# A change to a kernel

A Trainium2 kernel in raw Bass. Each change is traced through the code before it is run; then its result is given, and at the end why.

## The inputs

From the reference program:

~~~python
D_MODEL = 1024
BATCH = 1
SEQ = 256
DEPTH = 1
DEC_BATCH = 1
DEC_SEQ = 1024
PAST_LEN = 256
GRID_W = 64
EPS = 1e-6
D_FOURIER = 256
N_FOURIER_GROUPS = 4
D_FOURIER_GROUP = D_FOURIER // N_FOURIER_GROUPS
D_CONV = 256
CONV_WIDTH = 31
D_MLSTM = 512
N_HEADS_M = 4
HEAD_DIM_M = D_MLSTM // N_HEADS_M
N_DIRS = 2
CHUNK = 128
N_GATES = 2 * N_DIRS * N_HEADS_M
D_MIX = D_FOURIER + D_CONV + D_MLSTM
D_IN_PROJ = D_FOURIER + 2 * D_CONV + 4 * D_MLSTM + N_GATES
N_EXPERTS = 16
N_EXPERT_GROUPS = 4
EXPERTS_PER_GROUP = N_EXPERTS // N_EXPERT_GROUPS
TOP_K = 2
D_EXPERT = 256
N_MOD = 6
kernel_name = 'hybrid_fnet_conformer_mlstm_moe_diffusion_step'
~~~

The reference program's inputs, by name, type and shape:

~~~text
x_prompt: float32 [1, 256, 1024]
x_sample: float32 [1, 1024, 1024]
state_C: float32 [1, 1, 2, 4, 128, 128]
state_n: float32 [1, 1, 2, 4, 128]
state_m: float32 [1, 1, 2, 4]
c: float32 [1, 1024]
c_ctx: float32 [1024]
w_ada: float32 [1, 1024, 6144]
b_ada: float32 [1, 6144]
norm1_g: float32 [1, 1024]
norm2_g: float32 [1, 1024]
w_in: float32 [1, 1024, 2832]
w_fnet: float32 [1, 256, 256]
w_dw: float32 [1, 31, 256]
b_dw: float32 [1, 256]
conv_ln_g: float32 [1, 256]
conv_ln_b: float32 [1, 256]
w_pw: float32 [1, 256, 256]
b_gate: float32 [1, 16]
g_mh: float32 [1, 512]
w_out: float32 [1, 1024, 1024]
w_router: float32 [1024, 16]
b_router: float32 [16]
w_exp_gate: float32 [1, 16, 1024, 256]
w_exp_up: float32 [1, 16, 1024, 256]
w_exp_down: float32 [1, 16, 256, 1024]
final_g: float32 [1024]
~~~

## The kernel

This version passes the check below. Parts that the changes do not touch are left out, as marked.

~~~python
import numpy as np
import concourse.bass as bass
from concourse import mybir
from contextlib import ExitStack
F32 = mybir.dt.float32
F32R = mybir.dt.float32r
I32 = mybir.dt.int32
BF16 = mybir.dt.bfloat16
U32 = mybir.dt.uint32
ALU = mybir.AluOpType
ACT = mybir.ActivationFunctionType
AX = mybir.AxisListType
P = 128
D = 1024
KD = D // P
TP, TS = 256, 1024
T = TP + TS
NT = T // P
PT_TILES = TP // P
HT = T // 2
HTILES = NT // 2
GW = HT // 2
NH, HD = 4, 128
NE, NGRP, EPG = 16, 4, 4
FE = 256
# ... lines 26 to 29 left out
XA, CA, GT, QQ, KK, OO = 0, 2, 4, 6, 10, 14
NSLOT = 18
NADA = 48
ADA_FIRST = 16
ROWG = 36
NBLK = 36
# ... lines 36 to 47 left out
def program(nc, a, o):
# ... lines 49 to 63 left out
    with nc.sbuf_tensor("slot_parts", [P, NSLOT * T], F32R) as slot_parts:
        aTl = slot_parts[:, 19 * D:19 * D + 2 * FE].rearrange("p (b j t) -> p b j t", b=2, j=2)
    RB = sbuf("RB", [P, NSLOT * T])
    with nc.sbuf_tensor("row_of_slot", [P, 5 * D], F32R) as row_of_slot:
# ... lines 68 to 70 left out
        aTh = row_of_slot[:, xl0 + 2 * SK * P:xl0 + 2 * SK * P + 2 * FE].rearrange("p (b j t) -> p b j t", b=2, j=2)
# ... lines 72 to 103 left out
    PT = RB[:, :].rearrange("p (h s t) -> p h s t", h=2, s=NSLOT)
# ... lines 105 to 109 left out
    def xtile(t):
        h, i = divmod(t, HTILES)
        base = (h * NSLOT + (10 if h == 0 else 0)) * HT + i * D
        return RB[:, base:base + D]
    def xntile(t):
        h, i = divmod(t, HTILES)
        base = (h * NSLOT + (0 if h == 0 else 8)) * HT + i * D
        return RB[:, base:base + D]
# ... lines 118 to 126 left out
    possel = RB[0:16, 8 * HT:8 * HT + (HTILES - PT_TILES) * P].rearrange("r (i p) -> r i p", p=P)
    posb = (NSLOT + 16) * HT
    postab = RB[0:16, posb:posb + 512]
    poscol = RB[:, posb + 512:posb + 1024]
    SPAN0 = HT - TP
    HEAD = SPAN0 - PAD
    va = HTILES * NH * (HD + 1)
    uhead = RC[:, va:va + 2 * (PAD + SPAN0)].rearrange("p (j t) -> p j t", j=2)
    ub = (NSLOT + OO) * HT
    urest = RB[:, ub:ub + 2 * (3 * PAD + HT)].rearrange("p (j t) -> p j t", j=2)
    psum = ctx.enter_context(nc.psum_tensor("psum", [P, 8, 512], F32))
# ... lines 138 to 168 left out
    rowD = RB[0:ROWG, GT * HT:(GT + 2) * HT]
    rowE = RC[0:ROWG, va:va + T]
    rowG = RC[0:ROWG, va + T:va + 2 * T]
    rowF = RB[0:ROWG, (NSLOT + KK + 2) * HT:(NSLOT + KK + 4) * HT]
    rowW = RB[0:ROWG, (NSLOT + GT) * HT:(NSLOT + GT + 2) * HT]
# ... lines 174 to 177 left out
    sq = (RS[:, 2816:2816 + 2 * HT].rearrange("p (j t) -> p j t", j=2),
          RB[:, (NSLOT + GT) * HT:(NSLOT + GT + 2) * HT].rearrange("p (j t) -> p j t", j=2))
# ... lines 180 to 191 left out
    SCALE = HD ** -0.5
    def wout(k):
        reg = RS if k < 4 else RC
        return reg[:, (k % 4) * D:(k % 4 + 1) * D]
    g2row = RC[:, 4 * D:5 * D]
    A2 = RW[:, 0:2 * D].rearrange("p (s c) -> p s c", s=2)
    B2 = RW[:, 2 * D:4 * D].rearrange("p (s c) -> p s c", s=2)
    rb = (NSLOT + 10) * HT
    ga1 = RB[:, rb:rb + 2 * D].rearrange("p (s c) -> p s c", s=2)
    ga2 = RB[:, rb + 2 * D:rb + 4 * D].rearrange("p (s c) -> p s c", s=2)
    fg = RB[:, rb + 4 * D:rb + 5 * D]
    NX = 2
# ... lines 204 to 211 stand in the diff
    NTAB = 37 + NE + NE + P
    CONSTB = tabf[:, P:P + NTAB]
    b128 = CONSTB[:, 0:37]
    mod3 = CONSTB[:, 37:37 + NE]
    brow = CONSTB[:, 37 + NE:37 + 2 * NE]
    iota = CONSTB[:, 37 + 2 * NE:NTAB]
    tokid = tabf[:, P + NTAB:P + NTAB + NT]
    ties = tabf[:, P + NTAB + NT:P + NTAB + NT + EPG * EPG].rearrange("p (i j) -> p i j", i=EPG)
    wtok = sbuf("wtok", [P, NT, 2])
    idxS = maskb[:, 0:NBLK].bitcast(U32)
    idxsc = sbuf("idxsc", [P, 2, 1], U32)
    wslot, ofprompt = maskf[:, 0:NBLK], maskf[:, NBLK:2 * NBLK]
    idxU = maskb[:, NBLK:2 * NBLK + 1].bitcast(U32)
    idxc = sbuf("idxc", [P, 2, 1], U32)
    eidI = sbuf("eidI", [P, NBLK], I32)
    offI = sbuf("offI", [P, NBLK], I32)
    endI = sbuf("endI", [P, NE], I32)
# ... lines 229 to 235 stand in the diff
    xT = RW[:, 2 * D:4 * D].rearrange("p (b k t) -> p b k t", b=2, k=KD)
    mb = 3 * WE
    act_g = RB[:, mb:mb + 2 * FE].rearrange("p (b f) -> p b f", b=2)
    act_a = RB[:, mb + 2 * FE:mb + 4 * FE].rearrange("p (b f) -> p b f", b=2)
    assert mb + 4 * FE <= 19 * D and 19 * D + 2 * FE <= rb + 2 * D
    G_U = SK * 2 * FE
    D_U = KD * 2 * FE
    SPLIT0 = 2 * NCH + HK + NT - 1 + 2 + NT - MORE
    yb = RE[:, 0:2 * D].rearrange("p (b c) -> p b c", b=2)
    gmix, gmix_last = RC[:, 4 * D:5 * D], RE[:, 2 * D:3 * D]
    token = RE[:, 2 * D:2 * D + T]
    rowid = maskf[:, 2 * NBLK:3 * NBLK]
    yparts = esplit[:, 1, :, G_U:G_U + LATE * D].rearrange("p v (b c) -> p v b c", b=LATE)
    SUM_BANK = (4, 6, 2, 0)
    xacc = RB[:, 0:NT * D].rearrange("p (t c) -> p t c", t=NT)
    sqb = RB[:, 10 * D:12 * D].rearrange("p (b c) -> p b c", b=2)
    outb = RB[:, 12 * D:15 * D].rearrange("p (b c) -> p b c", b=3)
# ... lines 253 to 267 left out
    lg_ps = sem("lg_ps")
    lpart_ps = sem("lpart_ps")
# ... lines 270 to 274 left out
    tok_ps = sem("tok_ps")
    route_ok = sem("route_ok")
    w_full = sem("w_full")
# ... lines 278 to 291 left out
    idxs_ok = sem("idxs_ok")
# ... lines 293 to 397 left out
        last = n == NU - 1
        return [q for q, (m, _) in enumerate(DONE) if m + lag == n or (last and m + lag > n)]
    def tile_cols(t):
        h, i = divmod(t, HTILES)
        return h, slice(i * P, (i + 1) * P)
    xs_dram = nc.dram_tensor("xs_scratch", (TS, D), F32, kind="Internal").ap()
# ... lines 404 to 413 left out
    GBANK = (0, 1, 2, 3)
# ... lines 415 to 429 left out
    wsum, eidf, blk0, third = scratch(NT), scratch(NBLK), scratch(NBLK), scratch(NBLK)
    BATCH = NT - 3
    free0 = 10 * HT + NX * D
    pairs_a = [RB[:, free0 + i * 4 * NE * BATCH:free0 + (i + 1) * 4 * NE * BATCH] for i in range(2)]
    pairs_b = [scratch(4 * NE * (NT - BATCH), 1) for _ in range(2)]
    N2, NB2 = 2 * NT, 2 * BATCH
    big = scratch(max(N2 * NE, NBLK * 15, 2 * NE * NE), 1)
    inblk = scratch(NT * NBLK, 1).bitcast(BF16).rearrange("p (n b) -> p n b", b=NBLK)
    offhot_late = scratch((NT - BATCH) * P, 2).bitcast(BF16).rearrange("p (n o) -> p n o", o=P)
    offhot_batch = RA[:, 8 * D:8 * D + BATCH * P].bitcast(BF16).rearrange("p (n o) -> p n o", o=P)
    blkhot = scratch(2 * NT * NBLK, 2).bitcast(BF16).rearrange("p (n v b) -> p n v b", v=2, b=NBLK)
    blkw = scratch(3 * NT * NBLK, 2).bitcast(BF16).rearrange("p (n v b) -> p n v b", v=3, b=NBLK)
    wpart = scratch(3 * NT, 2).bitcast(BF16).rearrange("p (v n) -> p v n", v=3)
    wrest, padrow = scratch(2 * NT, 2), scratch(NBLK, 2)
# ... lines 444 to 449 left out
    picked = pairs_a[0][:, 0:2 * BATCH * NE]
# ... lines 451 to 462 left out
    def _(sp):
        for q in range(ADA_FIRST):
            if q == ADA_FIRST // 2:
                sp.dma_start(raw[:, 0], a["w_in"][0]).then_inc(raw_full[0], 16)
            if q < HTILES:
                t = (PT_TILES + q) % HTILES
                src = a["x_prompt"][t * P:(t + 1) * P] if t < PT_TILES else a["x_sample"][(t - PT_TILES) * P:(t - PT_TILES + 1) * P]
                sp.dma_start(xtile(t), src).then_inc(x_in[t], 16)
            sp.dma_start(ada_raw(q), a["w_ada"][ADA_ORDER[q]]).then_inc(ada_in[ADA_LANDED[q]], 16)
        for h in range(2):
            n0 = h * NCH
            def load_proj(n, r, c, free):
                sp.wait_ge(wlo_ok, free)
                src = a["w_in"][c] if isinstance(c, int) else a["w_in"][bass.ds(c, 1)].rearrange("a p k n -> (a p) k n")
                sp.dma_start(raw[:, r], src).then_inc(raw_full[r], 16)
            def load_ada(i, r, used):
                sp.wait_ge(ada_used, used)
                src = a["w_ada"][bass.ds(i, 1)].rearrange("a p k n -> (a p) k n")
                sp.dma_start(raw[:, r], src).then_inc(raw_full[r], 16)
# ... lines 482 to 489 left out
            if h == 0:
                sp.dma_start(raw[:, 3], a["w_ada"][ADA_FIRST + 1]).then_inc(raw_full[3], 16)
                load_proj(2, 0, 2, 1)
                for t in range(HTILES, NT):
# ... lines 494 to 538 left out
        for q in range(2):
            for n, p0 in ((ROWS64, 64), (ROWS96, 96)):
                src = a["b_ada64"] if p0 == 64 else a["b_ada96"]
                sp.dma_start(RA[p0 + q:p0 + q + 1, bada0:bada0 + n], src.rearrange("(a n) -> a n", a=1)).then_inc(pos_in, 16)
# ... lines 543 to 548 left out
        sp.dma_start(wr[:, :, :], a["w_router"]).then_inc(tab_in, 16)
# ... lines 550 to 571 left out
            sp.dma_start(wout(k), a["w_out"][k]).then_inc(wo_in, 16)
        sp.dma_start(g2row, a["norm2_g"].partition_broadcast(P)).then_inc(rows_b, 16)
        sp.wait_ge(mrow_out, 48)
        for q in range(2):
            sp.dma_start(A2[:, q], modrow_dram[q, 2 * D:3 * D].partition_broadcast(P)).then_inc(rows_b, 16)
            sp.dma_start(B2[:, q], modrow_dram[q, D:2 * D].partition_broadcast(P)).then_inc(rows_b, 16)
        for q in range(2):
            sp.dma_start(ga1[:, q], modrow_dram[q, 0:D].partition_broadcast(P)).then_inc(rows_b, 16)
        def load_x(t):
            src = a["x_prompt"][t * P:(t + 1) * P] if t < PT_TILES else xs_dram[(t - PT_TILES) * P:(t - PT_TILES + 1) * P]
            sp.dma_start(xr[:, t % NX], src).then_inc(x_in[t], 16)
        def store_h2(t):
# ... lines 584 to 589 stand in the diff
            if t + NX < NT:
                sp.wait_ge(x1_ok, 2 * (t + 1))
# ... lines 592 to 610 stand in the diff
        sp.dma_start(fg, a["final_g"].partition_broadcast(P)).then_inc(rows_b, 16)
        sp.wait_ge(route_ok, 4)
        sp.wait_ge(xg_full[0], 16)
        sp.wait_ge(xg_full[1], 16)
        def listed(n):
            e = sp.value_load(listI[0:1, n], min_val=0, max_val=NE - 1)
            return a["w_exp"][bass.ds(e, 1)].rearrange("a p n -> (a p) n")
        load_expert(2, listed(slice(2, 3)), 16 * WPART * 2)
        with sp.Fori(1, NE // 3) as i:
            for r in range(3):
                done = sp.value_load(endI[0:1, bass.ds(i * 3 + (r - 3), 1)], min_val=1, max_val=NBLK)
                src = listed(bass.ds(i * 3 + r, 1))
                sp.wait_ge(w_full, i * (48 * WPART) + 16 * WPART * r)
                sp.wait_ge(gu_ps, done)
                sp.wait_ge(wlo_ok, done * 3 + SPLIT0)
                load_expert(r, src, None)
        done = sp.value_load(endI[0:1, NE - 4:NE - 3], min_val=1, max_val=NBLK)
        src = listed(slice(NE - 1, NE))
        sp.wait_ge(gu_ps, done)
        sp.wait_ge(wlo_ok, done * 3 + SPLIT0)
        load_expert(0, src, 16 * WPART * (NE - 1))
        pairs = sp.value_load(tripm[0:1, 0:1], min_val=1, max_val=NBLK // 2 - 2)
        sp.wait_ge(out_done, 16 * 6)
        sp.wait_ge(route_ok, 5)
        sp.wait_ge(tok_ps, 2)
        sp.dma_start(token, a["token"].partition_broadcast(P)).then_inc(tab_in, 16)
        sp.wait_ge(w_full, 16 * WPART * NE)
        sp.wait_ge(onehot, 4 + LATE)
        sp.wait_ge(added, pairs * 32 + 16 * (3 - LATE))
# ... lines 640 to 648 left out
    def _(gp):
        nc.gpsimd.memset(ident[:, :], 0.0).then_inc(ident_ok, 1)
        gp.wait_ge(ident_ok, 1)
        gp.affine_select(out=ident[:, :], in_=ident[:, :], compare_op=ALU.not_equal, fill=1.0, base=0,
# ... lines 653 to 660 left out
        gp.wait_ge(const_ok, 3)
        gp.affine_select(out=maskf[:, :], in_=maskf[:, :], compare_op=ALU.is_ge, fill=NEG, base=0,
                         pattern=[[1, P]], channel_multiplier=-1).then_inc(const_ok, 1)
        gp.affine_select(out=maskb[:, :], in_=maskb[:, :], compare_op=ALU.is_ge, fill=NEG, base=0,
                         pattern=[[-1, P]], channel_multiplier=1).then_inc(const_ok, 1)
        gp.wait_ge(ident_ok, 4)
        for q, t in enumerate(INPUT_ORDER):
            gp.wait_ge(ss_ok, q + 1)
            nc.gpsimd.tensor_scalar(ss[:, 1, t:t + 1], ss[:, 0, t:t + 1], 1.0 / D, EPS, ALU.mult, ALU.add)\
                .then_inc(rstd_ok, 1)
            gp.wait_ge(rstd_ok, 2 * q + 1)
# ... lines 672 to 676 left out
        def head_rms(q):
            t = DONE[q][1]
            gp.wait_ge(hsq_ok, NH * (q + 1))
            nc.gpsimd.tensor_scalar(hss[:, 1, t], hss[:, 0, t], 1.0 / HD, EPS, ALU.mult, ALU.add).then_inc(hrs_ok, 1)
            gp.wait_ge(hrs_ok, 2 * q + 1)
            nc.gpsimd.tensor_tensor(hss[:, 2, t], hss[:, 1, t], mhalf[:, 0:NH], ALU.pow).then_inc(hrs_ok, 1)
        gp.wait_ge(ada_ev, 4 + NADA - ADA_FIRST)
        gp.wait_ge(pos_in, 48 + 64)
        gp.wait_ge(cen_ok, 4)
# ... lines 686 to 688 left out
        gp.wait_ge(mrow_ok, 2)
        gp.wait_ge(zero_out, 16)
        nc.gpsimd.memset(vaug[:, :, :, HD], 1.0).then_inc(ones_ok, 1)
        gp.wait_ge(gtr_ps, 4)
        gp.wait_ge(mrow_out, 48)
        nc.gpsimd.memset(Cst[:, 0:2], 0.0).then_inc(ones_ok, 1)
        for n, (c, d, t) in enumerate(UNITS):
            gp.wait_ge(den_ok, 3 * (n + 1))
            if n == 0:
                gp.wait_ge(fn_ok, JOINED)
            nc.gpsimd.tensor_tensor(Hd[:, d, t].rearrange("p (h e) -> p h e", h=NH), numb[:, :, 0:HD],
                                    dens[:, 2, :].unsqueeze(2).broadcast_to([P, NH, HD]), ALU.mult).then_inc(h_ok, 1)
            for q in due(n, 0):
                gp.wait_ge(h_ok, n + 1)
# ... lines 703 to 705 left out
        gp.wait_ge(var_ps, 2)
        nc.gpsimd.memset(onesd[:, :], 1.0).then_inc(const_ok, 1)
        gp.wait_ge(conv, 2 * TAPS)
        nc.gpsimd.memset(upper, 1.0).then_inc(tab_ok, 1)
        gp.wait_ge(tab_ok, 1)
        gp.affine_select(out=upper, in_=upper, compare_op=ALU.is_ge, fill=0.0, base=-1,
                         pattern=[[1, P]], channel_multiplier=-1).then_inc(tab_ok, 1)
        def root(n, col):
            gp.wait_ge(ss_ok, n)
            nc.gpsimd.tensor_scalar(ss[:, 1, col:col + 1], ss[:, 0, col:col + 1], 1.0 / D, EPS, ALU.mult, ALU.add).then_inc(rstd_ok, 1)
            gp.wait_ge(rstd_ok, 2 * n - 1)
# ... lines 717 to 722 left out
        gp.wait_ge(route_ok, 2)
        for b in range(2):
            gp.wait_ge(h2_out[b], STORED)
        for r in range(2):
            nc.gpsimd.tensor_copy(idxc[:, r], idxU[:, r:r + 1]).then_inc(idx_ok, 1)
        for r in range(2):
            gp.wait_ge(idx_ok, r + 1)
            fetch(r)
        gp.wait_ge(xg_full[0], 16)
        nc.gpsimd.tensor_copy(idxc[:, 0], idxU[:, 2:3]).then_inc(idx_ok, 1)
        def add_rows(r, n, following):
            gp.wait_ge(yb_ok, n + 2)
            if not isinstance(n, int) or n > 0:
                gp.wait_ge(added, n * 16)
            gp.wait_ge(idxs_ok, n + 1)
# ... lines 738 to 746 stand in the diff
            gp.wait_ge(xg_full[1 - j], i * 16 + 16 * (j + 1))
            col = i * 2 + (3 + j)
            nc.gpsimd.tensor_copy(idxc[:, 1 - j], idxU[:, col:col + 1] if isinstance(col, int) else idxU[:, bass.ds(col, 1)])\
              .then_inc(idx_ok, 1)
# ... lines 751 to 756 stand in the diff
        with gp.Fori(0, pairs) as i:
            for j in range(2):
                refill(i + 2, j)
                add_rows(j, i * 2 + (2 + j), bass.ds(i * 2 + (3 + j), 1))
        for j in range(3 - LATE):
            add_rows(j % 2, pairs * 2 + (2 + j), bass.ds(pairs * 2 + (3 + j), 1))
        for t in range(NT):
            root(2 * NT + t + 1, t)
# ... lines 765 to 771 stand in the diff
                return
            for b in range(2):
                act.wait_ge(h2tr_ps, NT + b)
                nc.scalar.activation(cols[:, b], psum[:, 4 + b, :], ACT.Copy).then_inc(h2T_ok, 1)
        def logits_part(t):
            act.wait_ge(lpart_ps, t + 1)
            nc.scalar.activation(part[t % 2][:, :], psum[:, 6 if t < BATCH else 7, 256:256 + P], ACT.Copy).then_inc(lpart_ok, 1)
        def final_square(t):
            if t in HELD:
                act.wait_ge(o_ps, O_ALL + t + 1)
            else:
                act.wait_ge(x1_ok, SUMS[t])
            if t >= 2:
# ... lines 785 to 812 left out
        for t in range(PT_TILES, HTILES):
# ... lines 814 to 824 left out
        def evac_half(h):
            for k in range(KD):
# ... lines 827 to 836 left out
                for b, (c0, c1) in enumerate(((0, TP), (TP, HT))):
# ... lines 838 to 847 left out
        def high(r, full, free):
            act.wait_ge(raw_full[r], full)
            if free is not None:
# ... lines 851 to 856 left out
        for h in range(2):
            n0 = h * NCH
            evac_half(h)
            if h == 0:
                high(1, 16, None)
                for t in range(PT_TILES, HTILES):
# ... lines 863 to 871 left out
            cols = slice(h * HT, (h + 1) * HT)
            nc.scalar.activation(LI[:, cols].rearrange("p (g t) -> p g t", g=2), psum[0:ROWG, bank:bank + 2, 0:GW],
                                 ACT.Identity, bias=gvec[:, 0:1]).then_inc(gates_ev, 1)
            nc.scalar.activation(LF[:, cols].rearrange("p (g t) -> p g t", g=2),
# ... lines 876 to 890 left out
            if h == 0:
                for t in range(HTILES, NT):
# ... lines 893 to 902 left out
            nc.scalar.activation(PT[:, h, GT:GT + 2], PT[:, h, GT:GT + 2], ACT.Sigmoid).then_inc(gt_sig, 1)
            if h == 0:
                act.wait_ge(xs_out, 16 * (HTILES - PT_TILES))
# ... lines 906 to 922 left out
            for j in range(NH):
                n = n0 + V0 + j
                if h == 0:
                    store_sample(HTILES + j)
# ... lines 927 to 961 left out
        def gate_columns(q):
            act.wait_ge(gtr_ps, q + 1)
            src = psum[:, GBANK[q], 0:NT * ROWG].rearrange("p (t r) -> p t r", r=ROWG)
            for d in range(2):
                nc.scalar.activation(gcol[:, q, :, d, :], src[:, :, 32 * d:32 * d + NH], ACT.Copy if q == 0 else ACT.Exp)\
# ... lines 967 to 1043 left out
        def mix_high(t):
            h, cols = tile_cols(t)
            act.wait_ge(half_ps, t if t <= MORE else t + 1)
            nc.scalar.activation(mixp[:, 0], PT[:, h, 0:HK, cols], ACT.Copy).then_inc(whi_ok, 1)
        def heads_high(t):
            h, cols = tile_cols(t)
# ... lines 1050 to 1055 left out
            nc.scalar.activation(headp[:, t % 2, 0], PT[:, h, QQ:QQ + 2, cols], ACT.Copy).then_inc(whi_ok, 1)
# ... lines 1057 to 1062 left out
        for t in range(NT):
# ... lines 1064 to 1067 left out
            if t == BATCH:
                act.wait_ge(lg_ps, BATCH)
                nc.scalar.activation(score[:, 0:BATCH * NE], psum[:, 6, 0:BATCH * NE], ACT.Sigmoid).then_inc(sig_ok, 1)
# ... lines 1071 to 1076 left out
        act.wait_ge(lg_ps, NT)
        nc.scalar.activation(score[:, BATCH * NE:], psum[:, 7, BATCH * NE:NTE], ACT.Sigmoid).then_inc(sig_ok, 1)
        act.wait_ge(route_ok, 3)
        pairs = act.value_load(tripm[0:1, 0:1], min_val=1, max_val=NBLK // 2 - 2)
# ... lines 1081 to 1088 left out
        def gate_high(r, blk, read):
            need = act.value_load(eidI[0:1, blk], min_val=16 * WPART, max_val=16 * WPART * NE)
            off = act.value_load(offI[0:1, blk], min_val=0, max_val=2 * WE)
            act.wait_ge(w_full, need)
            if read is not None:
                act.wait_ge(gu_ps, read)
            nc.scalar.activation(esplit[:, r, 0, 0:G_U], wexp[:, bass.ds(off, G_U)], ACT.Copy).then_inc(whi_ok, 1)
        def down_high(r, blk, read):
            need = act.value_load(eidI[0:1, blk], min_val=16 * WPART, max_val=16 * WPART * NE)
            off = act.value_load(offI[0:1, blk], min_val=0, max_val=2 * WE)
            act.wait_ge(w_full, need)
            if read is not None:
                act.wait_ge(dn_ps, read)
            for j in range(2):
                nc.scalar.activation(esplit[:, r, 0, G_U + j * D:G_U + (j + 1) * D], wexp[:, bass.ds(off + (D_U + j * D), D)], ACT.Copy)\
                    .then_inc(whi_ok, 1)
        def gate_silu(r, n):
            act.wait_ge(gu_ps, n)
            nc.scalar.activation(act_g[:, r], psum[:, r, 0:FE], ACT.Silu).then_inc(sg_ok, 1)
# ... lines 1108 to 1115 left out
        act.wait_ge(tok_ps, 2)
        gate_high(1, slice(1, 2), None)
        with act.Fori(0, pairs) as i:
# ... lines 1119 to 1125 left out
        n = pairs * 2 + 1
# ... lines 1127 to 1141 left out
    def _(pe):
# ... lines 1143 to 1176 left out
        positions(0, HTILES - PT_TILES)
# ... lines 1178 to 1183 left out
        for h in range(2):
            n0 = h * NCH
            def input_transposes(k):
                g = h * KD + k
                if k == 0:
                    pe.wait_ge(xn_ok, HTILES * (h + 1))
                    pe.wait_ge(x_pos, 2 * (HTILES - PT_TILES)) if h == 0 else pe.wait_ge(v_ok, 2 * NH)
# ... lines 1191 to 1196 left out
                for i in range(HTILES):
                    bank, col = (4, i) if i < 2 else (5, i - 2)
                    last = nc.tensor.transpose(psum[:, 2 * (k % 2) + bank, col * P:(col + 1) * P],
                                               xntile(h * HTILES + i)[:, k * P:(k + 1) * P], ident[:, :])
                last.then_inc(tr_ps, 1)
            def chunk(r, split, ev, first=False):
                pe.wait_ge(wlo_ok, split)
                if ev is not None:
# ... lines 1205 to 1225 left out
            def ada_slot(j, full, before, rows):
                pe.wait_ge(raw_full[2 + j], full)
                if before is not None:
# ... lines 1229 to 1242 left out
            def v_transposes(j):
# ... lines 1244 to 1247 left out
                for i in range(HTILES):
# ... lines 1249 to 1266 left out
        def mm(out, lhsT, rhs, start=True, stop=True, **kw_):
            return nc.tensor.matmul(out, lhsT, rhs, start=start, stop=stop, **kw_)
# ... lines 1269 to 1271 left out
        for h in range(2):
            for g in range(2):
                for j in range(2):
                    last = mm(psum[:, 4 + 2 * h + g, 0:GW], onesd[:, :], PT[:, h, CA + j, g * GW:(g + 1) * GW], j == 0, j == 1)
# ... lines 1276 to 1278 left out
        for j in range(2):
            for v in range(2):
                last = mm(psum[:, 4 + j, v * NG:(v + 1) * NG], bdcs[:, v * P:(v + 1) * P], wf[:, j, :])
# ... lines 1282 to 1289 left out
        def variance(h):
            pe.wait_ge(sq_ok, 2 * (h + 1))
            for g in range(2):
                for j in range(2):
                    last = mm(psum[:, VAR_BANK[h] + g, 0:GW], onesd[:, :], sq[h][:, j, g * GW:(g + 1) * GW], j == 0, j == 1)
# ... lines 1295 to 1302 left out
        for v in range(2):
            for j in range(2):
                last = mm(psum[:, 2, v * NG:(v + 1) * NG], fold_p[:, v, j, :], wfc[:, j, v, :], j == 0, j == 1)
        last.then_inc(ab_ps, 1)
        pe.wait_ge(var_ok, 2)
        for j in range(2):
            last = mm(psum[0:2, 0, 0:NG], mirror[:, 0, j, 0:Q4 + 1:Q4], wfc[:, j, 0, :], j == 0, j == 1)
        last.then_inc(ab_ps, 1)
        for g in range(4):
            for i in range(2):
                for j in range(2):
                    last = mm(psum[:, 4 + g, i * NG:(i + 1) * NG], fold[:, g, j, i * P:(i + 1) * P], wfc[:, j, g // 2, :], j == 0, j == 1)
# ... lines 1315 to 1318 left out
        for jo in range(2):
            out, c = psum[:, 1, jo * (P + 1):(jo + 1) * (P + 1)], slice(jo * P, (jo + 1) * P)
            mm(out, ABp[:, 0, c], ctp[:, 0:P + 1], True, False)
            mm(out, ABx[:, c], ctpx, False, True)
        for jo in range(2):
            last = mm(psum[:, 1, 2 * (P + 1) + jo * (P - 1):2 * (P + 1) + (jo + 1) * (P - 1)], ABp[:, 1, jo * P:(jo + 1) * P], ctp[:, P + 1:2 * P])
        last.then_inc(yt_ps, 1)
        pe.wait_ge(ab_ok, AB_X + 2)
        for jo in range(2):
            for i in range(2):
                last = mm(psum[:, 2 + jo, 0:Q4], AB[:, 1, i, jo * P:(jo + 1) * P], ctso[:, 0, i, :], i == 0, i == 1)
        last.then_inc(yt_ps, 1)
        pe.wait_ge(ab_ok, AB_X + 3)
        for jo in range(2):
            for i in range(2):
                mm(psum[:, 4 + jo, 0:Q4 + 1], AB[:, 0, i, jo * P:(jo + 1) * P], ctse[:, i, :], i == 0, False)
            last = mm(psum[:, 4 + jo, 0:Q4 + 1], ABx[:, jo * P:(jo + 1) * P], ctsx, False, True)
        last.then_inc(yt_ps, 1)
        pe.wait_ge(ab_ok, AB_ALL)
        for jo in range(2):
            for g in range(2):
                for i in range(2):
                    last = mm(psum[:, 6 + jo, g * Q4:(g + 1) * Q4], AB[:, 2 + g, i, jo * P:(jo + 1) * P], ctso[:, 1 + g, i, :], i == 0, i == 1)
        last.then_inc(yt_ps, 1)
        def pointwise(h):
            pe.wait_ge(z_ok, 2 * (h + 1))
            for jo in range(2):
                for g in range(2):
                    for j in range(2):
                        last = mm(psum[:, 4 * h + 2 * jo + g, 0:GW], wpw[:, j, jo * P:(jo + 1) * P], PT[:, h, CA + j, g * GW:(g + 1) * GW],
# ... lines 1349 to 1358 left out
        def scores(n):
            c, d, t = UNITS[n]
            h, cols = tile_cols(t)
            if n >= 1:
                pe.wait_ge(st_ok, n)
            for hd in range(NH):
                last = mm(psum[:, 0, hd * P:(hd + 1) * P], PT[:, h, KK + hd, cols], PT[:, h, QQ + hd, cols])
# ... lines 1366 to 1368 left out
            for hd in range(NH):
                last = nc.tensor.transpose(psum[:, 1, hd * P:(hd + 1) * P], PT[:, h, KK + hd, cols], ident[:, :])
# ... lines 1371 to 1373 left out
        for n, (c, d, t) in enumerate(UNITS):
            h, cols = tile_cols(t)
            m = before(n)
            if m is None:
# ... lines 1378 to 1383 left out
            for hd in range(NH):
                last = mm(psum[:, 4 + hd // 2, (hd % 2) * E1:(hd % 2 + 1) * E1], PT[:, h, QQ + hd, cols], Cst[:, c, hd])
# ... lines 1386 to 1391 left out
            for hd in range(NH):
                last = mm(psum[:, 2 + hd // 2, (hd % 2) * E1:(hd % 2 + 1) * E1], St[:, n % 2, hd], vaug[:, t, hd])
# ... lines 1394 to 1397 left out
            for hd in range(NH):
                last = mm(psum[:, 6 + hd // 2, (hd % 2) * E1:(hd % 2 + 1) * E1], kw[:, n % 2, hd], vaug[:, t, hd])
# ... lines 1400 to 1410 left out
            for k in range(KD):
                if k % 4 == 0 and (k == 0 or t == NT - 1):
                    pe.wait_ge(h2_ok, 2 * (t + 1) + (2 if k else 0))
                last = nc.tensor.transpose(psum[:, 4 + k // 4, (k % 4) * P:(k % 4 + 1) * P], h2[:, t % 2, k * P:(k + 1) * P],
                                           ident[:, :])
                if k == KD - 1 or (t == NT - 1 and k == 3):
                    last.then_inc(h2tr_ps, 1)
        def part_logits(t):
            pe.wait_ge(h2T_ok, t + 1)
            if t == BATCH:
                pe.wait_ge(mix_ok, NH * NT)
            for k in range(KD):
# ... lines 1423 to 1429 stand in the diff
            mm(psum[:, 6 if t < BATCH else 7, t * NE:(t + 1) * NE], part[t % 2][:, :], gsum4[:, :]).then_inc(lg_ps, 1)
        MIX = (0, 1, 2, 3, QQ, QQ + 1, QQ + 2, QQ + 3)
        pe.wait_ge(c_ok, NH * NU)
        pe.wait_ge(wo_in, 16 * 4)
        def positions_of(t0, t1, out):
            e = slice(t0 * NE, t1 * NE)
            mm(out, upper, taken[:, e], True, False)
            return mm(out, onesd[:, :], cum[:, e], False, True)
        for t in range(NT):
            h, cols = tile_cols(t)
            if t >= 2:
                pe.wait_ge(x1_ok, 2 * t - 3)
            for g, k in [(g, k) for g in range(2) for k in range(KD)] if t == NT - 1 else [(None, k) for k in range(KD)]:
# ... lines 1443 to 1449 left out
                if k == 6 and t >= 1 and g is None or k == 4 and g == 1:
                    route(t - 1)
                if k == 2 and g == 0:
# ... lines 1453 to 1455 left out
                    positions_of(0, BATCH, psum[:, 6, 0:BATCH * NE]).then_inc(pos_ps, 1)
# ... lines 1457 to 1468 left out
                for half in range(2) if g is None else (g,):
                    out, c = psum[:, 2 * (t % 2) + half, :], slice(half * 512, (half + 1) * 512)
                    if parts:
                        mm(out, parts[0], parts[2][:, c], k == 0, False)
                        mm(out, parts[0], parts[3][:, c], False, False)
                    else:
                        last = mm(out, PT[:, h, MIX[k], cols], wout(k)[:, c], k == 0, k == KD - 1)
                if parts:
                    for half in range(2) if g is None else (g,):
                        last = mm(psum[:, 2 * (t % 2) + half, :], parts[1], parts[2][:, half * 512:(half + 1) * 512], False, False)
                if (k == HK - 1 or (k == HK + 1 and t == MORE - 1)) and g is None:
# ... lines 1480 to 1494 left out
        positions_of(BATCH, NT, psum[:, 0, 0:(NT - BATCH) * NE])
        mm(psum[:, 1, 0:NE], onesd[:, :], total).then_inc(pos_ps, 1)
        def per_slot(rhs, bank, n, ready):
            pe.wait_ge(onehot, ready)
            for q in range(N2):
                last = mm(psum[:, bank, 0:n * NBLK], offhot(q), rhs[:, q], q == 0, q == N2 - 1)
            last.then_inc(tok_ps, 1)
# ... lines 1502 to 1505 left out
        pe.wait_ge(route_ok, 3)
        pairs = pe.value_load(trip[0:1, 0:1], min_val=1, max_val=NBLK // 2 - 1)
        def x_trans(r, full, read):
            pe.wait_ge(xg_full[r], full)
            if read is not None:
# ... lines 1511 to 1515 left out
        def gate_up(r, blk, have, split):
            need = pe.value_load(eidI[0:1, blk], min_val=16 * WPART, max_val=16 * WPART * NE)
            off = pe.value_load(offI[0:1, blk], min_val=0, max_val=2 * WE)
            pe.wait_ge(w_full, need)
            pe.wait_ge(xt_ok, have)
            for k in range(SK, KD):
                mm(psum[:, r, :], xT[:, r, k], wexp[:, bass.ds(off + k * 2 * FE, 2 * FE)], k == SK, False)
            pe.wait_ge(xl_ok, have)
            pe.wait_ge(wlo_ok, split)
            for k in range(SK):
                for xp, v in ((xTh, 0), (xTl, 0), (xTh, 1)):
                    last = mm(psum[:, r, :], xp[:, r, k], esplit[:, r, v, k * 2 * FE:(k + 1) * 2 * FE], False,
# ... lines 1528 to 1535 left out
        def down(r, n, split, bank=2):
# ... lines 1537 to 1541 left out
            for g in range(2):
                for j in range(2):
                    c = G_U + j * D + g * 512
                    for ap, v in ((aTh, 0), (aTl, 0), (aTh, 1)):
                        last = mm(psum[:, bank + g, :], ap[:, r, j], esplit[:, r, v, c:c + 512], j == 0 and ap is aTh and v == 0,
# ... lines 1547 to 1552 left out
        with pe.Fori(0, pairs) as i:
# ... lines 1554 to 1558 left out
        a_trans(0, pairs * 2 + 1)
        down(0, pairs * 2 + 1, pairs * 6 + (SPLIT0 + 3), 0)
        def held_rows(t):
            pe.wait_ge(x_in[t], 64 if t == NT - 1 else 48)
            for g in range(2):
                mm(summed_rows(t)[:, g], ident[:, :], xacc[:, t, g * 512:(g + 1) * 512], True, False)
        def late_rows(t, b):
            for v in range(2):
                for g in range(2):
                    last = mm(summed_rows(t)[:, g], owner[:, b, t * P:(t + 1) * P], yparts[:, v, b, g * 512:(g + 1) * 512],
# ... lines 1569 to 1571 left out
        pe.wait_ge(xt_ok, pairs * 2 + 2)
# ... lines 1573 to 1591 left out
    def _(dve):
# ... lines 1593 to 1600 left out
        def add_pos(t):
            s = t - PT_TILES
            dve.wait_ge(x_in[t], 32 if t == NT - 1 else 16)
            if t < HTILES:
                dve.wait_ge(posr_ps, s + 1)
            x = xtile(t)
            if t < HTILES:
                nc.vector.tensor_tensor(x[:, 0:512], x[:, 0:512], psum[:, 4 + s], ALU.add).then_inc(x_pos, 1)
            else:
                dve.wait_ge(pos_rows, 16 * (NT - HTILES) * (P // GRID_W))
# ... lines 1611 to 1615 left out
        for t in range(PT_TILES, HTILES):
            add_pos(t)
        for t in INPUT_ORDER[0:HTILES]:
            norm(t)
        def modulation(i):
# ... lines 1621 to 1623 left out
            cols = psum[:, 2 * i, 0:2 * ADA_FIRST].rearrange("p (m s) -> p s m", s=2)
            g1 = colv[:, C_G1 + 4 * i:C_G1 + 4 * i + 4].unsqueeze(1).broadcast_to([P, 2, 4])
            nc.vector.tensor_tensor(mod[:, :, k], cols[:, :, k], bada[:, k].unsqueeze(1).broadcast_to([P, 2, 4]), ALU.add).then_inc(mod_ok, 1)
            nc.vector.tensor_tensor(mod[:, :, kc], cols[:, :, kc], bada[:, kc].unsqueeze(1).broadcast_to([P, 2, 4]), ALU.add).then_inc(mod_ok, 1)
# ... lines 1628 to 1726 left out
        def mix_tile(t):
            h, cols = tile_cols(t)
            dve.wait_ge(htr_ps, t + 1)
            for hd in range(NH):
                nc.vector.scalar_tensor_tensor(PT[:, h, QQ + hd, cols], psum[:, 7, hd * P:(hd + 1) * P],
                                               colv[:, C_GMH + hd:C_GMH + hd + 1], PT[:, h, OO + hd, cols],
# ... lines 1733 to 1736 left out
        add_pos(HTILES)
        add_pos(HTILES + 1)
        low(4, 5)
        for t in range(HTILES + 2, NT):
            add_pos(t)
        low(5, 6)
        norm(HTILES)
        norm(HTILES + 1)
        low(6, 7)
        for t in range(HTILES + 2, NT):
# ... lines 1747 to 1750 left out
        nc.vector.tensor_tensor(uprompt[:, :, PAD:PAD + TP], PT[:, 0, CA:CA + 2, 0:TP], PT[:, 0, GT:GT + 2, 0:TP],
                                ALU.mult).then_inc(u_ok, 1)
        nc.vector.memset(uhead[:, :, 0:PAD], 0.0).then_inc(u_ok, 1)
        nc.vector.tensor_tensor(uhead[:, :, PAD:], PT[:, 0, CA:CA + 2, TP:HT], PT[:, 0, GT:GT + 2, TP:HT],
# ... lines 1755 to 1758 left out
        rest = [p for j in range(2) for p in ((j, urest[:, j], PT[:, 0, CA + j, TP + HEAD:HT], PAD),
                                              (j, urest[:, j, PAD:], PT[:, 1, CA + j], HT))]
# ... lines 1761 to 1771 left out
        nc.vector.memset(urest[:, :, 2 * PAD + HT:], 0.0).then_inc(u_ok, 1)
# ... lines 1773 to 1784 left out
        nc.vector.tensor_tensor(urest[:, :, 2 * PAD:2 * PAD + HT], PT[:, 1, CA:CA + 2], PT[:, 1, GT:GT + 2],
# ... lines 1786 to 1799 left out
        xa0, xa1 = PT[:, 0, XA:XA + 2, TP:HT], PT[:, 1, XA:XA + 2]
        for v, op in ((0, ALU.add), (1, ALU.subtract)):
            nc.vector.tensor_tensor(mirror[:, v, :, 1:SPAN0], xa0[:, :, 1:SPAN0], xa1[:, :, HT - SPAN0 + 1:HT][:, :, ::-1], op).then_inc(fold_ok, 1)
# ... lines 1803 to 1825 left out
        for h in range(2):
            dve.wait_ge(rst_ok, 3 + h)
            x = PT[:, h, CA:CA + 2]
            nc.vector.tensor_tensor(x, x, sq[h][:, 1].unsqueeze(1).broadcast_to([P, 2, HT]), ALU.mult).then_inc(scl_ok, 1)
# ... lines 1830 to 1863 left out
        nc.vector.tensor_tensor(xa1[:, :, P + 2:HT:2], even[:, :, 1:Q4][:, :, ::-1], sin_even[:, :, 1:Q4][:, :, ::-1], ALU.add).then_inc(fn_ok, 1)
        nc.vector.tensor_tensor(xa1[:, :, P + 1:HT:2], odd[:, :, ::-1], sin_odd[:, :, ::-1], ALU.add).then_inc(fn_ok, 1)
# ... lines 1866 to 1898 left out
        def mix_low(t):
            h, cols = tile_cols(t)
            dve.wait_ge(whi_ok, mix_split(t))
            nc.vector.tensor_tensor(mixp[:, 1], PT[:, h, 0:HK, cols], mixp[:, 0].bitcast(F32), ALU.subtract).then_inc(wlo_ok, 1)
        def heads_low(t):
            h, cols = tile_cols(t)
# ... lines 1905 to 1910 left out
            nc.vector.tensor_tensor(headp[:, t % 2, 1], PT[:, h, QQ:QQ + 2, cols], headp[:, t % 2, 0].bitcast(F32), ALU.subtract).then_inc(wlo_ok, 1)
# ... lines 1912 to 1920 left out
        def then(ins):
            rsteps[0] += 1
            ins.then_inc(rstep, 1)
            dve.wait_ge(rstep, rsteps[0])
# ... lines 1925 to 1952 left out
        def slots_in(t0, t1, position, prod, hot):
# ... lines 1954 to 1961 left out
            then(nc.vector.scalar_tensor_tensor(offs[:, q], full_of[:, q], -float(P), place_in[:, q], ALU.mult, ALU.add))
# ... lines 1963 to 1991 left out
        for t in range(NT):
# ... lines 1993 to 2000 left out
            for i, c in enumerate(halves(t)):
# ... lines 2002 to 2007 left out
                nc.vector.tensor_tensor(x1[:, t % 2, c], x1[:, t % 2, c], xr[:, t % NX, c], ALU.add).then_inc(x1_ok, 1)
# ... lines 2009 to 2014 left out
            if t == BATCH:
                dve.wait_ge(sig_ok, 1)
                choose(0, BATCH, *pairs_a)
                nc.vector.nop().then_inc(onehot, 1)
            if t == BATCH + 1:
                dve.wait_ge(pos_ps, 1)
                slots_in(0, BATCH, psum[:, 6, 0:BATCH * NE], picked, offhot_batch)
        then(nc.vector.tensor_scalar(gfree[:, 6 * N2 + 60:6 * N2 + 61], tokid[:, 0:1], 1.0, None, ALU.add))
        dve.wait_ge(sig_ok, 2)
        choose(BATCH, NT, *pairs_b)
# ... lines 2025 to 2037 left out
        then(nc.vector.tensor_tensor_scan(ends, counts, nblk, 0.0, ALU.mult, ALU.add))
        then(nc.vector.tensor_tensor(counts, ends, nblk, ALU.subtract))
        then(nc.vector.tensor_tensor(both, hot12, counts.unsqueeze(1).unsqueeze(1).broadcast_to([P, NT, 2, NE]), ALU.mult))
        then(nc.vector.tensor_reduce(base_of.rearrange("p (t j) -> p t j", j=2), both, AX.X, ALU.add))
        slots_in(BATCH, NT, psum[:, 0, 0:(NT - BATCH) * NE], big[:, 0:2 * (NT - BATCH) * NE], offhot_late)
        then(nc.vector.tensor_tensor(base_of, base_of, full_of, ALU.add))
        then(nc.vector.tensor_tensor(inblk, base_of.unsqueeze(2).broadcast_to([P, N2, NBLK]),
                                     iota[:, 0:NBLK].unsqueeze(1).broadcast_to([P, N2, NBLK]), ALU.is_equal))
        nc.vector.tensor_scalar(blkhot[:, :, 0], inblk, gfree[:, 6 * N2 + 60:6 * N2 + 61], None, ALU.mult)
        nc.vector.tensor_tensor(blkhot[:, :, 1].rearrange("p (t j) b -> p t j b", j=2), inblk.rearrange("p (t j) b -> p t j b", j=2),
                                iota[:, 0:NT].unsqueeze(2).unsqueeze(3).broadcast_to([P, NT, 2, NBLK]), ALU.mult).then_inc(onehot, 1)
        ee = big[:, 0:NBLK * 15].rearrange("p (b e) -> p b e", e=15)
        then(nc.vector.tensor_tensor(ee, ends[:, 0:15].unsqueeze(1).broadcast_to([P, NBLK, 15]),
# ... lines 2051 to 2067 stand in the diff
        then(nc.vector.tensor_scalar(eidf[:, 0:17], iota[:, 1:35:2], ends[:, 15:16], None, ALU.is_lt))
        then(nc.vector.tensor_reduce(gsum[:, 0:1], eidf[:, 0:17], AX.X, ALU.add))
        then(nc.vector.tensor_copy(trip[:, :], gsum[:, 0:1]))
        for j in range(2):
            then(nc.vector.tensor_scalar(tripm[:, j:j + 1], gsum[:, 0:1], -1.0 - j, None, ALU.add))
        nc.vector.memset(eidf[:, 0:1], 0.0).then_inc(dn_ps, 1)
        nc.vector.nop().then_inc(route_ok, 1)
        then(nc.vector.memset(total, 1.0))
        then(nc.vector.tensor_tensor_scan(nblk, total, counts, 0.0, ALU.mult, ALU.add))
        then(nc.vector.tensor_tensor(counts, counts, nblk, ALU.mult))
        then(nc.vector.tensor_scalar(counts, counts, -1.0, None, ALU.add))
        re_ = big[:, 0:NE * NE].rearrange("p (r e) -> p r e", e=NE)
# ... lines 2080 to 2088 left out
        nc.vector.nop().then_inc(route_ok, 1)
        def slot_weights():
            w20 = wtok[:, :, :].rearrange("p t j -> p (t j)")
            then(nc.vector.tensor_copy(wpart[:, 0], w20))
            then(nc.vector.tensor_tensor(wrest, w20, wpart[:, 0], ALU.subtract))
            then(nc.vector.tensor_copy(wpart[:, 1], wrest))
            then(nc.vector.tensor_tensor(wpart[:, 2], wrest, wpart[:, 1], ALU.subtract))
            for v in range(3):
                last = nc.vector.tensor_tensor(blkw[:, :, v], inblk, wpart[:, v].unsqueeze(2).broadcast_to([P, N2, NBLK]), ALU.mult)
            last.then_inc(onehot, 1)
        def slot_rows():
            then(nc.vector.tensor_scalar(wsum[:, 0:1], tokid[:, 0:1], float(T), None, ALU.add))
            then(nc.vector.scalar_tensor_tensor(eidf, psum[:, 2, NBLK:2 * NBLK], float(P), blk0, ALU.mult, ALU.add))
            then(nc.vector.tensor_scalar(ofprompt[:, :], eidf, float(TP), None, ALU.is_lt))
            then(nc.vector.tensor_scalar(padrow, psum[:, 2, 0:NBLK], 0.0, wsum[:, 0:1], ALU.is_equal, ALU.mult))
            nc.vector.tensor_tensor(rowid, eidf, padrow, ALU.add)
            nc.vector.tensor_tensor(idxS[:, :], eidf, padrow, ALU.add).then_inc(route_ok, 1)
# ... lines 2106 to 2108 left out
        def slot_weights_in():
            dve.wait_ge(tok_ps, 2)
            then(nc.vector.tensor_copy(wslot[:, :], psum[:, 3, 0:NBLK]))
            then(nc.vector.tensor_tensor(wslot[:, :], wslot[:, :], psum[:, 3, NBLK:2 * NBLK], ALU.add))
            ins = nc.vector.tensor_tensor(wslot[:, :], wslot[:, :], psum[:, 3, 2 * NBLK:3 * NBLK], ALU.add)
            ins.then_inc(yb_ok, 1)
        pairs = dve.value_load(tripm[0:1, 1:2], min_val=1, max_val=NBLK // 2 - 3)
        def product(r, n):
            dve.wait_ge(sg_ok, n)
            nc.vector.tensor_tensor(act_a[:, r], act_g[:, r], psum[:, r, FE:2 * FE], ALU.mult).then_inc(a_ok, 1)
# ... lines 2119 to 2126 left out
        def gate_low(r, blk, split):
            off = dve.value_load(offI[0:1, blk], min_val=0, max_val=2 * WE)
            dve.wait_ge(whi_ok, split)
            nc.vector.tensor_tensor(esplit[:, r, 1, 0:G_U], wexp[:, bass.ds(off, G_U)], esplit[:, r, 0, 0:G_U], ALU.subtract)\
                .then_inc(wlo_ok, 1)
        def down_low(r, blk, split):
            off = dve.value_load(offI[0:1, blk], min_val=0, max_val=2 * WE)
            for j in range(2):
                dve.wait_ge(whi_ok, split + j)
                c = slice(G_U + j * D, G_U + (j + 1) * D)
                nc.vector.tensor_tensor(esplit[:, r, 1, c], wexp[:, bass.ds(off + (D_U + j * D), D)], esplit[:, r, 0, c], ALU.subtract)\
                    .then_inc(wlo_ok, 1)
        def gate_rows(n, col, dst, before):
            dve.wait_ge(yb_ok, before)
            nc.vector.scalar_tensor_tensor(dst, ga2[:, 0], ofprompt[:, col], ga2[:, 1], ALU.mult, ALU.add).then_inc(gmix_ok, 1)
        def scaled_rows(r, n, col, bank, gates):
            dve.wait_ge(dn_ps, n + 2)
            if not isinstance(n, int):
                dve.wait_ge(added, n * 16 - 16)
            dve.wait_ge(gmix_ok, n + 1)
            nc.vector.scalar_tensor_tensor(yb[:, r].rearrange("p (b c) -> p b c", b=2), psum[:, bank:bank + 2, :], wslot[:, col],
                                           gates.rearrange("p (b c) -> p b c", b=2), ALU.mult, ALU.mult).then_inc(yb_ok, 1)
        def out_rows(r, n, col):
            gate_rows(n, col, gmix, n + 1)
# ... lines 2151 to 2159 stand in the diff
        slot_weights_in()
        x_low(1, 2)
        gate_low(1, slice(1, 2), SPLIT0 + 4)
        gate_difference()
        for j in range(2):
            a_low(j, 1 + j)
            x_low(j, 3 + j)
            down_low(1 - j, slice(1 + j, 2 + j), SPLIT0 + 5 + 3 * j)
            product(1 - j, 2 + j)
            out_rows(j, j, slice(j, j + 1))
            gate_low(j, slice(2 + j, 3 + j), SPLIT0 + 7 + 3 * j)
        with dve.Fori(0, pairs) as i:
# ... lines 2172 to 2178 left out
        n = pairs * 2 + 2
        a_low(0, n + 1)
        x_low(0, n + 3)
        down_low(1, bass.ds(n + 1, 1), pairs * 6 + (SPLIT0 + 11))
        product(1, n + 2)
        out_rows(0, n, bass.ds(n, 1))
        gate_low(0, bass.ds(n + 2, 1), pairs * 6 + (SPLIT0 + 13))
        a_low(1, n + 2)
        down_low(0, bass.ds(n + 2, 1), pairs * 6 + (SPLIT0 + 14))
# ... lines 2188 to 2221 left out
def host_arrays(x):
# ... lines 2223 to 2231 left out
    for d in range(2):
        for kind in range(2):
            src = 2816 + d * 8 + kind * 4
            gates[:, 64 * kind + 32 * d:64 * kind + 32 * d + 4] = w_in[:, src:src + 4]
# ... lines 2236 to 2258 left out
    def angles(n, rows, cols):
        return 2 * np.pi * ((rows[:, None] * cols[None, :]) % n) / n
# ... lines 2261 to 2287 left out
    arrays["possel"] = np.ascontiguousarray(sel[:, 0:HTILES - PT_TILES])
# ... lines 2289 to 2298 left out
    gu = np.concatenate([wg, wu], axis=2).reshape(NE, KD, P, 2 * FE).transpose(0, 2, 1, 3).reshape(NE, P, -1)
    arrays["w_exp"] = cut(np.concatenate([gu, wd.reshape(NE, 2, P, D).transpose(0, 2, 1, 3).reshape(NE, P, -1)], axis=2))
# ... lines 2301 to 2314 left out
~~~

## The check

Each version is built for the chip and then run in the instruction-level simulator with its race detector on. The run must end, and the outputs must be finite and agree with the reference within bounds. A version can fail by a data race, a semaphore race, a deadlock, NaN or inf, wrong values, a read of memory that it has not written, or a refusal by the build. The simulator fills memory that was never written with NaN and refuses most reads of bytes that still belong to an earlier tile.

## Change 1, to the kernel above

~~~diff
--- before.py
+++ after.py
@@ -204,8 +204,11 @@
     xr = RB[:, 10 * HT:10 * HT + NX * D].rearrange("p (b c) -> p b c", b=NX)
     x1 = RA[:, 5 * D:7 * D].rearrange("p (b c) -> p b c", b=2)
     h2 = RE[:, 0:2 * D].rearrange("p (b c) -> p b c", b=2)
-    h2T = [RB[:, GT * HT:GT * HT + D].rearrange("p (k t) -> p k t", k=KD),
-           RB[:, (NSLOT + GT) * HT:(NSLOT + GT) * HT + D].rearrange("p (k t) -> p k t", k=KD)]
+    WE = KD * 2 * FE + 2 * D
+    FREED = HTILES
+    def h2T(t):
+        at = (NSLOT + GT) * HT if t % 2 else GT * HT if t < FREED else 10 * HT + NX * D + 8 * NE * (NT - 3)
+        return RB[:, at:at + D].rearrange("p (k t) -> p k t", k=KD)
     wr = sbuf("wr", [P, KD, 2 * NE])
     tabf = uprompt[:, :, :].rearrange("p a b -> p (a b)")
     upper = tabf[:, 0:P]
@@ -229,7 +232,6 @@
     listI = sbuf("listI", [P, NE], I32)
     trip = sbuf("trip", [P, 1], I32)
     tripm = sbuf("tripm", [P, 2], I32)
-    WE = KD * 2 * FE + 2 * D
     WPART = 3
     wexp = RB[:, 0:3 * WE]
     xg = RW[:, 0:2 * D].rearrange("p (b c) -> p b c", b=2)
@@ -584,6 +586,14 @@
             sp.wait_ge(h2_ok, 2 * (t + 1) + (2 if t == NT - 1 else 0))
             sp.dma_start(h2_dram[t * P:(t + 1) * P], h2[:, t % 2]).then_inc(h2_out[t % 2], 16)
             sp.dma_start(acc_dram[t * P:(t + 1) * P], x1[:, t % 2]).then_inc(h2_out[t % 2], 16)
+        WP = WE // WPART
+        def load_part(r, src, q):
+            sp.dma_start(wexp[:, r * WE + q * WP:r * WE + (q + 1) * WP], src[:, q * WP:(q + 1) * WP]).then_inc(w_full, 16)
+        def load_expert(r, src, came):
+            if came is not None:
+                sp.wait_ge(w_full, came)
+            for q in range(WPART):
+                load_part(r, src, q)
         for t in range(NX):
             load_x(t)
         for t in range(NT):
@@ -592,19 +602,15 @@
                 load_x(t + NX)
             if t < NT - 1:
                 store_h2(t)
-        WP = WE // WPART
-        def load_expert(r, src, came):
-            if came is not None:
-                sp.wait_ge(w_full, came)
-            for q in range(WPART):
-                sp.dma_start(wexp[:, r * WE + q * WP:r * WE + (q + 1) * WP], src[:, q * WP:(q + 1) * WP]).then_inc(w_full, 16)
+            if FREED <= t < FREED + WPART:
+                sp.wait_ge(lpart_ps, FREED)
+                load_part(0, a["w_exp"][0], t - FREED)
         sp.wait_ge(o_ps, O_ALL)
         sp.wait_ge(x1_ok, X1_ALL)
         sp.wait_ge(wlo_ok, SPLIT0)
+        sp.wait_ge(lpart_ps, NT - 1)
         load_expert(1, a["w_exp"][1], None)
         store_h2(NT - 1)
-        sp.wait_ge(lg_ps, NT)
-        load_expert(0, a["w_exp"][0], None)
         sp.wait_ge(mix_ok, NH * NT)
         for q in range(2):
             sp.dma_start(ga2[:, q], modrow_dram[q, 3 * D:4 * D].partition_broadcast(P)).then_inc(rows_b, 16)
@@ -738,9 +744,6 @@
             nc.gpsimd.tensor_copy(idxsc[:, 1 - r], idxS[:, following]).then_inc(idxs_ok, 1)
             nc.gpsimd.indirect_dma_start(acc_dram, bass.IndirectOffsetOnAxis(ap=idxsc[:, r], axis=0), yb[:, r], None,
                                          compute_op=ALU.add).then_inc(added, 16)
-        gp.wait_ge(route_ok, 5)
-        nc.gpsimd.tensor_copy(idxsc[:, 0], idxS[:, 0:1]).then_inc(idxs_ok, 1)
-        pairs = gp.value_load(tripm[0:1, 1:2], min_val=1, max_val=NBLK // 2 - 3)
         def refill(i, j):
             gp.wait_ge(xt_ps, i * 2 + (j + 1))
             gp.wait_ge(idx_ok, i * 2 + (3 + j))
@@ -751,6 +754,9 @@
             fetch(j)
         for j in range(2):
             refill(0, j)
+        gp.wait_ge(route_ok, 5)
+        nc.gpsimd.tensor_copy(idxsc[:, 0], idxS[:, 0:1]).then_inc(idxs_ok, 1)
+        pairs = gp.value_load(tripm[0:1, 1:2], min_val=1, max_val=NBLK // 2 - 3)
         for j in range(2):
             refill(1, j)
             add_rows(j, j, slice(j + 1, j + 2))
@@ -765,7 +771,7 @@
     @block.scalar
     def _(act):
         def h2_transposed(t):
-            cols = h2T[t % 2][:, :, :].rearrange("p (b k) t -> p b (k t)", b=2)
+            cols = h2T(t).rearrange("p (b k) t -> p b (k t)", b=2)
             act.wait_ge(h2tr_ps, t + 1)
             if t < NT - 1:
                 nc.scalar.activation(cols, psum[:, 4:6, :], ACT.Copy).then_inc(h2T_ok, 1)
@@ -1423,7 +1429,7 @@
                 if k == 4 and t == NT - 1:
                     pe.wait_ge(h2T_ok, NT + 1)
                 g = 32 * (k % 4)
-                last = mm(psum[g:g + 32, 6 if t < BATCH else 7, 256:256 + P], wr[:, k], h2T[t % 2][:, k], k < 4, k >= 4)
+                last = mm(psum[g:g + 32, 6 if t < BATCH else 7, 256:256 + P], wr[:, k], h2T(t)[:, k], k < 4, k >= 4)
             last.then_inc(lpart_ps, 1)
         def logits(t):
             pe.wait_ge(lpart_ok, t + 1)
@@ -2051,17 +2057,17 @@
                                      iota[:, 0:NBLK].unsqueeze(2).broadcast_to([P, NBLK, 15]), ALU.is_le))
         then(nc.vector.tensor_scalar(counts, nblk, 0.0, None, ALU.is_gt))
         then(nc.vector.memset(counts[:, 0:2], 1.0))
+        dve.wait_ge(tok_ps, 1)
+        then(nc.vector.tensor_scalar(blk0, psum[:, 2, 0:NBLK], -1.0, 0.0, ALU.add, ALU.max))
+        nc.vector.memset(idxU[:, NBLK:NBLK + 1], 0).then_inc(route_ok, 1)
+        nc.vector.scalar_tensor_tensor(idxU[:, 0:NBLK], psum[:, 2, NBLK:2 * NBLK], float(P), blk0, ALU.mult, ALU.add).then_inc(route_ok, 1)
         then(nc.vector.tensor_tensor(ee, ee, counts[:, 0:15].unsqueeze(1).broadcast_to([P, NBLK, 15]), ALU.mult))
         then(nc.vector.tensor_reduce(eidf, ee, AX.X, ALU.add))
-        then(nc.vector.tensor_scalar(third, eidf, 1.0, 1.0, ALU.max, ALU.add))
+        then(nc.vector.tensor_scalar(third, eidf, 1.0, None, ALU.add))
         then(nc.vector.tensor_scalar(eidI[:, :], third, 16.0 * WPART, None, ALU.mult))
         m5 = big[:, 0:NBLK * 5].rearrange("p (b m) -> p b m", m=5)
         then(nc.vector.tensor_tensor(m5, eidf.unsqueeze(2).broadcast_to([P, NBLK, 5]),
                                      iota[:, 3:16:3].unsqueeze(1).broadcast_to([P, NBLK, 5]), ALU.is_ge))
-        dve.wait_ge(tok_ps, 1)
-        then(nc.vector.tensor_scalar(blk0, psum[:, 2, 0:NBLK], -1.0, 0.0, ALU.add, ALU.max))
-        nc.vector.memset(idxU[:, NBLK:NBLK + 1], 0).then_inc(route_ok, 1)
-        nc.vector.scalar_tensor_tensor(idxU[:, 0:NBLK], psum[:, 2, NBLK:2 * NBLK], float(P), blk0, ALU.mult, ALU.add).then_inc(route_ok, 1)
         then(nc.vector.tensor_reduce(third, m5, AX.X, ALU.add))
         then(nc.vector.scalar_tensor_tensor(eidf, third, -3.0, eidf, ALU.mult, ALU.add))
         then(nc.vector.tensor_scalar(offI[:, :], eidf, float(WE), None, ALU.mult))
@@ -2151,9 +2157,9 @@
             scaled_rows(r, n, col, 2, gmix)
         for b in range(2):
             dve.wait_ge(h2_out[b], STORED)
-        slot_weights()
         gate_low(0, slice(0, 1), SPLIT0 + 1)
         x_low(0, 1)
+        slot_weights()
         slot_rows()
         down_low(0, slice(0, 1), SPLIT0 + 2)
         product(0, 1)
~~~

### Trace

1. The hunks, in order.
 - h2T becomes a function. Odd t keeps RB from (18+4)*640 = 14080. Even t below FREED = 5 keeps 2560, and even t from 5 up gets 10*HT + NX*D + 8*NE*(NT-3) = 6400 + 2048 + 896 = 9344. WE = 4096 + 2048 = 6144 is defined earlier.
 - WE's old definition goes.
 - SP: `load_part` and `load_expert` are defined before the tile loop.
 - SP: expert 0 is loaded as parts at t = 5, 6, 7 behind `lpart_ps` 5. Expert 1 now waits `lpart_ps` 9. The `lg_ps` wait and the later expert 0 load go.
 - GpSimd: the `route_ok` 5 wait, the first `idxsc` copy and `pairs` move behind `refill(0, j)`.
 - ACT and PE: h2T is called as a function.
 - DVE: the idxU block moves up, and `third` loses its `max` with 1.
 - DVE: `slot_weights()` moves behind `gate_low(0)` and `x_low(0, 1)`.

2. Does h2T(6) or h2T(8) at RB 9344..10368 hit live bytes? `pairs_a` is two areas of 4*16*7 = 448 columns from free0 = 8448, so it ends at 9344, exactly where h2T begins. xr is 6400..8448. In PT half 0 the bytes belong to OO slots 14 to 16, read by `mix_tile(t)` for t < 5. The mixed values in QQ feed output tiles 0 to 4. Tile 6's transposes wait `h2_ok` for tile 6, which comes behind those tiles' products, so the OO reads are over. The per-tile `mix_ok` wait on PE is in a left-out part; the data dependence is what the printed lines show. No clash is visible.

3. Reuse inside h2T: t = 8 overwrites what `part_logits(6)` reads. The distance of two tiles between users of one address is unchanged, and the ACT copy still waits `h2tr_ps`. For t = 4 and t = 6 the addresses now differ. The new operand is float32 SBUF in the same layout of 8 by 128 columns, legal for an ACT output and a PE operand.

4. Who lives in RB 0..6144 when expert 0's parts land? With WP = 6144/3 = 2048, the parts are 0..2048, 2048..4096 and 4096..6144. The occupants are PT half 0 slots 0 to 9 and h2T for t = 0, 2, 4. MIX reads slots 0..3 and 6..9 of half 0 only for tiles 0 to 4. `mix_high`, `mix_low` and the heads splits for those tiles feed the same products. `sp.wait_ge(lpart_ps, FREED)` needs five `part_logits`, and number five needs h2(4), hence x1(4), hence tile 4's product. The Trainium skill states that MATMULs complete in program order. h2T(4) is read by that fifth `part_logits` itself, so the wait covers it.

5. Expert 1 is at 6144..12288, over xr, pairs_a and the new h2T area. `x1_ok` X1_ALL covers xr. pairs_a's batch use in `choose` and `slots_in` is issued on DVE at t = 7 and t = 8, before the last x1. `sp.wait_ge(lpart_ps, NT - 1)` is 9, which is `part_logits(8)`, the last reader of 9344. h2T(9) lies at 14080, in slot 2 (12288..18432), loaded behind `route_ok` 4. The addresses close.

6. Can SP stall at t = 5? It has by then loaded x for tiles up to 7 and stored h2(5). `part_logits(4)` depends on h2(4) and its ACT copy, so the PE can reach it without x(8). `lpart_ps` 9 needs tile 8, whose x and stores are already issued. No cycle appears.

7. The `w_full` counts. Each part adds 16, so an expert adds 48. Before the change, experts 1 and 0 were both issued without a wait, and `third` was max(eidf, 1) + 1, so no reader asked for less than 2*48 = 96, the total of both. After it, `third` = eidf + 1, and block 0 with eidf = 0 gives eidI = 48. The readers use it: `need = act.value_load(eidI[0:1, blk], ...)`, `act.wait_ge(w_full, need)`, and the same in PE `gate_up`. The value 48 is within min_val = 16*WPART.

8. Is 48 reached only by expert 0's parts? SP issues three DMAs at t = 5, 6, 7, then waits `o_ps`, `x1_ok`, `wlo_ok` and `lpart_ps`, then runs `load_expert(1, a["w_exp"][1], None)`. With `came` None there is no `w_full` wait. None of these four waits needs a reader of expert 0's bytes, and the printed consumers of `w_full` come later. So six DMAs raise one semaphore, of which ACT waits for 48.

9. Does issuing from one queue order them? On DMA queues the Trainium skill says completion is not FIFO per issuing engine: sixteen engines each post +1 independently, and two DMAs in flight on one semaphore let the later one's increments satisfy a wait meant for the earlier. Here, if one engine lags in expert 0's part 2, that part gives 15, and one increment of expert 1's first part makes 48. A wait for 48 with nothing else before it would pass with part of expert 0 missing. The long gap between t = 7 and expert 1's issue makes this unlikely in time but orders nothing.

10. Compare the other loads as a test of the suspicion. `load_expert(2, ..., 16 * WPART * 2)` waits 96 first; the Fori waits `i * (48 * WPART) + 16 * WPART * r`; the last waits 16*WPART*15. Slot 2 holds no earlier expert, so its wait protects the count rather than the bytes. At expert 1 the corresponding wait for 48 is absent, while readers now need that threshold alone. The suspicion stands.

11. The idxU block: `tok_ps` 1 depends on blkhot, whose `onehot` increment precedes it, so waiting earlier does not block. blk0 is written with `then` before idxU reads it, and `route_ok` still counts 1, 2 there, then 3, 4, 5 in order. eidf is written afterwards and is not used by the idxU line. This closes.

12. `slot_weights()` after `x_low(0, 1)`: `x_low` presumably depends on PE's `x_trans(0)`. If PE runs `per_slot(blkw, ...)` before that `x_trans`, PE waits for `onehot` and DVE waits for PE. Those PE calls lie in left-out lines, so the order is not decided here. The same holds for `refill(0, 1)`, now ahead of `route_ok` 5: it needs `xt_ps` 2, and the PE order that yields it is unseen. The move itself only lets gathers start earlier, and `idxsc` is still copied before the first `add_rows`.

13. Weighing: the address moves close. The order of PE against the DVE move stays open. Taken alone, the wait for 48 on `w_full` is unsound on what is printed, on any schedule: a reader that knows nothing more can be satisfied by expert 1's increments. A detector of semaphore races would be expected to report it at that wait, before any wrong value shows. Stale weights are the less likely visible form. The forecast is a semaphore race.

Verdict before the run: it fails with a semaphore race (chance of passing: 13 in 100).

### Result

The version passed the check. It also gave the right result on a Trainium2 chip.

## Why change 1 passed

A near version failed with a data race:

~~~text
RaceCondition: Single-core race (core 0)
WRITE(RB) without proper synchronization with prior op READ(RB) which is PE instruction #3840, but this WRITE is only synchronized with PE instructions through #3837. The current op is SDMA packets on HWDGE queue of SP (qSPDynamicHW) engines 0,1,2,3,4,5,6,7,8,9,10,11,12,13,14,15 (#213 on engine 0).
Prior Instruction I-5830 :  PE Matmult out=[dt.float32@psum_set+265984:[[4096, 32], [1, 128]]] in=[dt.float32@RB_set+9600:[[23040, 128], [1, 128]], dt.float32@wr_set+64:[[256, 128], [1, 32]]] start_tensor_calc=True stop_tensor_calc=False tile_size=(128, 32) tile_position=(0, 64) 
[cut]
~~~

From that version to this one:

~~~diff
--- before.py
+++ after.py
@@ -609,4 +609,5 @@
         sp.wait_ge(x1_ok, X1_ALL)
         sp.wait_ge(wlo_ok, SPLIT0)
+        sp.wait_ge(lpart_ps, NT - 1)
         load_expert(1, a["w_exp"][1], None)
         store_h2(NT - 1)
~~~

The riskiest place is expert 1's load over the moved `h2T`. With NT = 10, even tiles from 5 up put `h2T` at RB 9344 to 10368, while `load_expert(1, ...)` fills 6144 to 12288; its second part (8192 to 10240) and third part both meet that area. The last reader there is `part_logits(8)`, which raises `lpart_ps` to 9. `sp.wait_ge(lpart_ps, NT - 1)` therefore holds the load until that read is complete.

The near version lacks only this line, and its message names the pair. RB+9600 is 9344 + 2*128, so k = 2. `wr` offset 64 and tile position 64 agree. The PSUM offset 265984 is 64*4096 + 7*512 + 256, which is bank 7; that bank is used for t >= 7, so t = 8. The waits on `o_ps`, `x1_ok` and `wlo_ok` reached PE only through #3837, and the read is #3840.

Before the change `h2T` lay at 2560 and 14080, outside expert 1's slot, and expert 0, which covers 2560, waited for `lg_ps` NT. The deciding rule, a WRITE ordered after the prior READ, comes from the message. Expert 0's early parts are held by `lpart_ps` 5, whose last matmul reads `h2T(4)`.

The trace in hindsight. Step 13 fails by judging the wait for 48 alone; its "unsound on what is printed, on any schedule" is too strong, since block 0's readers come behind waits on `h2_out` for `STORED`, which need `store_h2(9)`, issued on SP behind all six loads, and each engine's increment lands after its earlier writes. Step 5 had already closed the deciding access with the right line.

The counts in step 7 are correct: block 0 can ask for 48 of the 96 that six DMAs raise on `w_full`, but all six have landed by then. The DMA page does warn that such a wait can pass early while both DMAs are in flight. The passing version still asks for 48, but behind the `h2_out` waits. The run did not report it, and the chip result was right.

What went unchecked was what the readers of `w_full` had already waited for when they ask for 48. Step 12 rightly stays open, since its PE order is left out.

To carry over. When a scratch tile moves into an area that a later DMA refills, find the tile's last reader and check that the DMA's issuer waits for a count that covers that read. Keep a completion-count hazard from a skill page apart from a forecast of what the checker reports.
